# A change to a kernel

A Trainium2 kernel in Tile. Each change is traced through the code before it is run; then its result is given, and at the end why.

## The inputs

From the reference program:

~~~python
D_MODEL = 1024
BATCH = 1
SEQ = 512
DEPTH = 1
D_MIX = D_MODEL
D_RNN = D_MIX // 2
RNN_BLOCKS = 8
RNN_BW = D_RNN // RNN_BLOCKS
CONV_W = 4
RG_C = 8.0
D_ATT = D_MIX - D_RNN
HEAD_DIM = 64
N_HEADS = D_ATT // HEAD_DIM
Q_BLOCK = 128
D_FF = 2816
N_IN = 2 * D_RNN + 3 * D_ATT
EPS = 1e-6
kernel_name = "hybrid_rglru_stickbreaking_macaron"
_drawn_inputs = setup_inputs
def setup_inputs(seed: int = 0) -> dict:
    key = jax.random.key(seed)
    ks = jax.random.split(key, 24)
    f32 = jnp.float32
    def nrm(k, shape, scale):
        return jax.random.normal(k, shape, f32) * scale
    def gain(k, n):
        return 1.0 + 0.02 * jax.random.normal(k, (DEPTH, n), f32)
    a_base = jax.random.uniform(ks[13], (DEPTH, D_RNN), f32, 0.9, 0.999)
    s = a_base ** (1.0 / RG_C)
    rg_lambda = jnp.log(s) - jnp.log1p(-s)
    return {
        "x": nrm(ks[0], (BATCH, SEQ, D_MODEL), 1.0),
        "ffn1_norm": gain(ks[1], D_MODEL),
        "ffn1_w_gate": nrm(ks[2], (DEPTH, D_MODEL, D_FF), D_MODEL ** -0.5),
        "ffn1_w_up": nrm(ks[3], (DEPTH, D_MODEL, D_FF), D_MODEL ** -0.5),
        "ffn1_w_down": nrm(ks[4], (DEPTH, D_FF, D_MODEL), D_FF ** -0.5),
        "mix_norm": gain(ks[5], D_MODEL),
        "w_in": nrm(ks[6], (DEPTH, D_MODEL, N_IN), D_MODEL ** -0.5),
        "conv_w": nrm(ks[7], (DEPTH, CONV_W, D_RNN), CONV_W ** -0.5),
        "conv_b": nrm(ks[8], (DEPTH, D_RNN), 0.01),
        "rg_w_a": nrm(ks[9], (DEPTH, RNN_BLOCKS, RNN_BW, RNN_BW), RNN_BW ** -0.5),
        "rg_b_a": nrm(ks[10], (DEPTH, D_RNN), 0.01),
        "rg_w_x": nrm(ks[11], (DEPTH, RNN_BLOCKS, RNN_BW, RNN_BW), RNN_BW ** -0.5),
        "rg_b_x": nrm(ks[12], (DEPTH, D_RNN), 0.01),
        "rg_lambda": rg_lambda,
        "q_norm": gain(ks[14], HEAD_DIM),
        "k_norm": gain(ks[15], HEAD_DIM),
        "rnn_out_norm": gain(ks[16], D_RNN),
        "attn_out_norm": gain(ks[17], D_ATT),
        "w_out": nrm(ks[18], (DEPTH, D_MIX, D_MODEL), D_MIX ** -0.5),
        "ffn2_norm": gain(ks[19], D_MODEL),
        "ffn2_w_gate": nrm(ks[20], (DEPTH, D_MODEL, D_FF), D_MODEL ** -0.5),
        "ffn2_w_up": nrm(ks[21], (DEPTH, D_MODEL, D_FF), D_MODEL ** -0.5),
        "ffn2_w_down": nrm(ks[22], (DEPTH, D_FF, D_MODEL), D_FF ** -0.5),
    }
def setup_inputs(seed=0):
    import zlib
    import numpy as np
    out = dict(_drawn_inputs(seed))
    spreads = {}
    factors = {'ffn1_norm': 5.355,
     'mix_norm': 2.892,
     'rg_b_a': 64.0,
     'rg_b_x': 64.0,
     'q_norm': 8.0,
     'k_norm': 8.0,
     'rnn_out_norm': 133.124,
     'attn_out_norm': 137.052,
     'ffn2_norm': 30.559,
     'conv_b': 6.765}
    for name, (base, spread) in spreads.items():
        noise = np.random.default_rng([zlib.crc32(name.encode()), seed]).standard_normal(out[name].shape)
        drawn = base * np.exp(spread * noise) if base else spread * noise
        out[name] = __import__('jax').numpy.asarray(drawn.astype(out[name].dtype))
    for name, factor in factors.items():
        out[name] = (out[name] * factor).astype(out[name].dtype)
    return out
~~~

## The kernel

This version passes the check below.

~~~python
from contextlib import ExitStack, nullcontext
import concourse.bass as bass
import concourse.tile as tile
from concourse import mybir
from concourse.masks import make_identity
from concourse._compat import with_exitstack
F32 = mybir.dt.float32
F32R = mybir.dt.float32r
BF16 = mybir.dt.bfloat16
AF = mybir.ActivationFunctionType
ALU = mybir.AluOpType
PSUM = bass.MemoryType.PSUM
P = 128
T = 512
D = 1024
KD = D // P
DFF = 2816
NF = DFF // P
DR = 512
NJ = DR // P
NB = T // P
HD = 64
NH = 8
EPS = 1e-6
RG_C = 8.0
PLAIN = 6
CHUNKS = [6, 6, 6, 4]
TH = T // 2
WARM = 9
STEPS = "ZFZFZWZFWZWFZWZPWZFWZWZPWZFWZWPWFCWFPCCSCR"
C_G1, C_GM, C_G2 = 0, 8, 16
C_CW, C_CB, C_BA, C_BX, C_LAM = 24, 40, 44, 48, 52
C_RN, C_AN, C_QN, C_KN = 56, 60, 64, 65
NVEC = 66
@with_exitstack
def hybrid_layer_kernel(
    ctx: ExitStack,
    tc: tile.TileContext,
    xT: bass.AP,
    vecs: bass.AP,
    wg1: bass.AP,
    wu1: bass.AP,
    wd1: bass.AP,
    w_rg: bass.AP,
    w_qkv: bass.AP,
    w_gate: bass.AP,
    w_out: bass.AP,
    wg2: bass.AP,
    wu2: bass.AP,
    wd2: bass.AP,
    out: bass.AP,
):
    nc = tc.nc
    const = ctx.enter_context(tc.tile_pool(name="const", bufs=1))
    wpool = ctx.enter_context(tc.tile_pool(name="wpool", bufs=3))
    xpool = ctx.enter_context(tc.tile_pool(name="xpool", bufs=1))
    stat = ctx.enter_context(tc.tile_pool(name="stat", bufs=2))
    banks = {}
    def psum(name, **tags):
        if banks:
            banks.pop("stack").close()
        banks["stack"] = ExitStack()
        banks["pool"] = banks["stack"].enter_context(
            tc.tile_pool(name=f"ps_{name}", bufs=1, space=PSUM, reuse_waits="tile")
        )
        banks["tags"] = tags
    def f32(ap):
        return ap.bitcast(F32)
    def bank(name, tag="b"):
        return banks["pool"].tile([P, T], F32, tag=tag, name=name, bufs=banks["tags"][tag])
    mhalf = const.tile([P, 8], F32, tag="mhalf", name="mhalf")
    nc.vector.memset(mhalf, -0.5)
    vec = const.tile([P, NVEC], F32, tag="vec", name="vec")
    nc.scalar.dma_start(vec, vecs)
    warm = const.tile([P, 8], F32, tag="warm", name="warm")
    nc.scalar.activation(warm, mhalf, AF.Sigmoid)
    ones = const.tile([P, P], F32, tag="ones", name="ones")
    nc.vector.memset(ones, 1.0)
    ident = const.tile([P, P], F32, tag="ident", name="ident")
    make_identity(nc, ident)
    fut = const.tile([P, P], F32, tag="fut", name="fut")
    nc.vector.memset(fut, 0.0)
    nc.gpsimd.affine_select(
        out=fut, in_=fut, pattern=[[-1, P]], compare_op=ALU.is_gt, fill=-1e30, base=0, channel_multiplier=1
    )
    halves_b = []
    for src, n in ((ident, "ident_b"), (fut, "fut_b")):
        t = const.tile([P, 2, P], BF16, tag=n, name=n)
        for half in range(2):
            for to in range(2):
                nc.vector.tensor_copy(t[to * HD : (to + 1) * HD, half, :], src[half * HD : (half + 1) * HD, :])
        halves_b.append(t)
    ident_b, fut_b = halves_b
    x = [xpool.tile([P, T], F32, tag=f"x{k}", name=f"x{k}") for k in range(KD)]
    def weights(src, name, n=KD * P, rows=1):
        raw = wpool.tile([P, n], F32, tag="wr", name=f"r_{name}")
        nc.sync.dma_start(raw if rows == 1 else raw.rearrange("p (k m) -> p k m", k=rows), src)
        return parts(raw, name, n)
    def parts(raw, name, n):
        hi = wpool.tile([P, n], F32R, tag="wh", name=f"h_{name}", bufs=4)
        nc.scalar.copy(hi, raw)
        lo = wpool.tile([P, n], F32R, tag="wl", name=f"l_{name}", bufs=4)
        nc.vector.tensor_sub(lo, raw, f32(hi))
        return hi, lo
    def weights_early(*args):
        with tc.high_priority(offset=200):
            return weights(*args)
    def mm3(out_, wh, wl, ah, al, start, stop):
        nc.tensor.matmul(out_, wh, ah, start=start, stop=False)
        nc.tensor.matmul(out_, wh, al, start=False, stop=False)
        return nc.tensor.matmul(out_, wl, ah, start=False, stop=stop)
    class Normed:
        def __init__(self, name):
            self.name = name
            self.h, self.l = {}, {}
            self.acc = None
        def add(self, xk, gain, j):
            n = self.name
            h = xpool.tile([P, T], F32R, tag="xh", name=f"xh_{n}{j}", bufs=8)
            high = nc.scalar.activation(h, xk, AF.Copy, scale=gain)
            l = xpool.tile([P, T], F32R, tag="xl", name=f"xl_{n}{j}", bufs=8)
            nc.vector.scalar_tensor_tensor(
                l, xk, gain, f32(h), op0=ALU.mult, op1=ALU.subtract
            )
            self.h[j], self.l[j] = h, l
            return high
        def square(self, xk, j, engine=None):
            n = self.name
            if self.acc is None:
                self.acc = stat.tile([P, T], F32, tag="sqa", name=f"sqa_{n}", bufs=1)
                nc.scalar.activation(self.acc, xk, AF.Square)
            else:
                sq = stat.tile([P, T], F32, tag="sq", name=f"sq_{n}{j}")
                nc.scalar.activation(sq, xk, AF.Square)
                (engine or nc.gpsimd).tensor_add(self.acc, self.acc, sq)
        def rsqrt(self, dim, tag="y"):
            n = self.name
            pt = self.pt = bank(f"pst_{n}", tag)
            for b in range(NB):
                self.summed = nc.tensor.matmul(
                    pt[:, b : b + 1],
                    self.acc[:, b * P : (b + 1) * P],
                    ones[:, 0:1],
                    start=True,
                    stop=True,
                )
            m = stat.tile([P, NB], F32, tag="m", name=f"m_{n}")
            nc.vector.tensor_scalar(
                m, pt[:, 0:NB], 1.0 / dim, EPS, op0=ALU.mult, op1=ALU.add
            )
            r = stat.tile([P, NB], F32, tag="r", name=f"r_{n}")
            nc.gpsimd.tensor_tensor(r, m, mhalf[:, 0:NB], op=ALU.pow)
            self.r = r
        def spread(self, same=False):
            n, r = self.name, self.r
            pt = self.pt if same else bank(f"psr_{n}", "y")
            for b in range(NB):
                self.spreading = nc.tensor.transpose(
                    pt[:, b * P : (b + 1) * P], r[:, b : b + 1].to_broadcast([P, P]), ident
                )
            rb = stat.tile([P, T], F32, tag="rb", name=f"rb_{n}", bufs=1)
            nc.scalar.copy(rb, pt)
            self.rb = rb
    B11, B21, B22, T1, T2, T3, T4 = range(7)
    def ffn(name, xn, wg, wu, wd, first, done):
        def products(f, between=None, tag="b"):
            n = f"{name}{f}"
            c = f % 2 * KD * P
            gh, gl = weights(wg[f // 2][:, c : c + KD * P], f"g{n}")
            uh, ul = weights(wu[f // 2][:, c : c + KD * P], f"u{n}")
            pg, pu = (bank(f"{p}{n}", tag) for p in ("pg", "pu"))
            each = ((pg, gh, gl), (pu, uh, ul))
            order = [(e, k) for e in each for k in range(KD)]
            if f == 0:
                order = [(e, k) for k in range(KD) for e in each]
            for i, ((pt, wh, wl), k) in enumerate(order):
                s = slice(k * P, (k + 1) * P)
                mm3(pt, wh[:, s], wl[:, s], xn.h[k], xn.l[k], k == 0, k == KD - 1)
                if between and i == KD - 1:
                    between()
            return pg, pu
        if first:
            ahead = first()
            ahead.append(products(len(ahead), tag="y"))
        else:
            ahead = [products(0), products(1)]
            xn.rsqrt(D)
            ahead.append(products(len(ahead), xn.spread, "y"))
        rb = xn.rb
        with tc.tile_pool(name=f"ffn_{name}", bufs=1, reuse_waits="tile") as fp:
            def flat(ap):
                return ap.rearrange("p c t -> p (c t)")
            def pair_tiles(p):
                n = f"{name}{p}"
                g = fp.tile([P, 4, TH], F32, tag="g", name=f"gg{n}", bufs=2)
                u = fp.tile([P, 4, TH], F32, tag="u", name=f"uu{n}")
                return g, u
            def split(u, p, i):
                n = f"{name}{p}"
                h = fp.tile([P, 2, T], F32R, tag=f"hh{i}", name=f"hh{n}")
                l = fp.tile([P, 2, T], F32R, tag=f"hl{i}", name=f"hl{n}")
                for t in range(2):
                    src = flat(u[:, 2 * t : 2 * t + 2, :])
                    nc.scalar.copy(h[:, t, :], src)
                    nc.vector.tensor_sub(l[:, t, :], src, f32(h[:, t, :]))
                return [(h[:, t, :], l[:, t, :]) for t in range(2)]
            def plain(p, i):
                g, u = pair_tiles(p)
                for t in range(2):
                    f = 2 * p + t
                    if f == len(ahead):
                        ahead.append(products(f))
                    gg, uu = flat(g[:, 2 * t : 2 * t + 2, :]), flat(u[:, 2 * t : 2 * t + 2, :])
                    pg, pu = ahead[f]
                    nc.vector.tensor_mul(gg, pg, rb)
                    nc.scalar.activation(gg, gg, AF.Silu)
                    nc.vector.tensor_mul(uu, pu, rb)
                    last = nc.vector.tensor_mul(uu, uu, gg)
                    if f < PLAIN - 2:
                        plain.last = last
                return split(u, p, i)
            held = {}
            def operands():
                extra = [6]
                def tiles(n):
                    if extra[0]:
                        extra[0] -= 1
                        i = extra[0]
                        return [fp.tile([P, 2, TH], F32R, tag=f"x{c}{i}", name=f"x{c}_{n}") for c in "hl"]
                    return [
                        xpool.tile([P, 2, TH], F32R, tag=f"x{c}", name=f"x{c}_{n}", bufs=8) for c in "hl"
                    ]
                for k in range(KD // 2):
                    n = f"s{name}{k}"
                    b = fp.tile([P, 8, TH], F32, tag="b", name=f"b{n}")
                    for kk, o in ((2 * k, b[:, 0:2, :][:, ::-1, :]), (2 * k + 1, b[:, 2:4, :])):
                        h, l = (f32(p[kk]).rearrange("p (c t) -> p c t", c=2) for p in (xn.h, xn.l))
                        nc.vector.tensor_add(o, h, l)
                        nc.vector.tensor_mul(o, o, rb.rearrange("p (c t) -> p c t", c=2))
                    nc.vector.tensor_sub(
                        b[:, 4:8:2, :], b[:, 1:4:2, :], b[:, 0:1, :].to_broadcast([P, 2, TH])
                    )
                    for o, t, m in ((5, 4, 3), (7, 5, 2)):
                        nc.vector.scalar_tensor_tensor(
                            b[:, o, :], b[:, t, :], -1.0, b[:, m, :], op0=ALU.mult, op1=ALU.subtract
                        )
                    for s in (B11, B22, T2, T4):
                        if s == T4 and k % 2:
                            h, l, o = *operands.last, 1
                        else:
                            h, l = tiles(f"{n}_{s}")
                            o = 0
                        w = 1 if s == T4 else 2
                        if w == 1:
                            operands.last = h, l
                        src = b[:, s + 1 : s + 1 + w, :]
                        nc.scalar.copy(h[:, o : o + w, :], src)
                        nc.vector.tensor_sub(l[:, o : o + w, :], src, f32(h[:, o : o + w, :]))
                        for i in range(w):
                            held[k, s + i] = h[:, o + i, :], l[:, o + i, :]
            def matrix(w, c, p):
                n = f"{c}{name}{p}"
                q = 4 * P
                raw = fp.tile([P, 4, q], F32, tag="raw", name=f"r{n}", bufs=3)
                nc.sync.dma_start(raw, w[p].rearrange("p (s w) -> p s w", s=4))
                sums = fp.tile([P, 3, q], F32, tag="sums", name=f"s{n}", bufs=2)
                with tc.issue_after(plain.last.ins):
                    nc.vector.tensor_add(sums[:, 1, :], raw[:, 2, :], raw[:, 0, :])
                s1 = raw[:, 0, :]
                nc.vector.tensor_add(s1, s1, raw[:, 1, :])
                nc.vector.tensor_add(sums[:, 0, :], raw[:, 2, :], s1)
                nc.vector.tensor_add(sums[:, 2, :], raw[:, 3, :], sums[:, 0, :])
                groups = [
                    [raw[:, 2:4, :]],
                    [sums[:, 0:1, :], raw[:, 0:1, :]],
                    [sums[:, 1:3, :]],
                    [raw[:, 1:2, :]],
                ]
                ws = []
                def get(group):
                    if group < len(ws):
                        return ws[group]
                    width = sum(a.shape[1] for a in groups[group]) * q
                    hi = wpool.tile([P, width], F32R, tag="wh", name=f"h_{n}{group}", bufs=4)
                    lo = wpool.tile([P, width], F32R, tag="wl", name=f"l_{n}{group}", bufs=4)
                    o = 0
                    for a in groups[group]:
                        a = flat(a)
                        to = slice(o, o + a.shape[1])
                        nc.scalar.copy(hi[:, to], a)
                        nc.vector.tensor_sub(lo[:, to], a, f32(hi[:, to]))
                        o += a.shape[1]
                    ws.append((hi, lo))
                    return hi, lo
                px, py = (bank(f"p{i}{n}", "b")[:, :TH] for i in "xy")
                def product(pt, group, half, b, start):
                    wh, wl = get(group)
                    for k in range(KD // 2):
                        s = slice((half * 4 + k) * P, (half * 4 + k + 1) * P)
                        bh, bl = held[k, b]
                        for i, (l, r) in enumerate(((wh, bh), (wh, bl), (wl, bh))):
                            nc.tensor.matmul(
                                pt, l[:, s], r, start=start and k == 0 and i == 0,
                                stop=k == KD // 2 - 1 and i == 2, skip_group_check=True,
                            )
                return [
                    (px, 0, 0, B11, True), (py, 0, 1, B21, True),
                    (px, 1, 0, T2, False), (py, 1, 1, T1, True),
                    (px, 2, 0, T3, False), (py, 2, 1, B22, False),
                    (px, 3, 0, T4, False),
                ], product
            def fast(p, i):
                g, u = pair_tiles(p)
                def keep(o, c):
                    def after(pt):
                        nc.scalar.copy(o[:, c, :], pt)
                    return after
                def add(o, c):
                    def after(pt):
                        nc.vector.tensor_add(o[:, c, :], pt, o[:, c, :])
                    return after
                def last_gate(pt):
                    nc.scalar.activation(g[:, 2, :], pt, AF.Silu, scale=-1.0)
                both = {}
                for c, w, o, end in (("g", wg, g, last_gate), ("u", wu, u, keep(u, 2))):
                    after = [keep(o, 0), add(o, 0), keep(o, 1), keep(o, 3), add(o, 3), add(o, 1), end]
                    steps, product = matrix(w, c, p)
                    both[c] = [(product, *z) for z in zip(steps, after)]
                for c in "g0 g1 u0 u1 g2 g3 u2 u3 g4 g5 u4 g6 u5 u6".split():
                    product, step, after = both[c[0]][int(c[1])]
                    product(*step)
                    after(step[0])
                    if c == "g5":
                        nc.scalar.activation(flat(g[:, 0:2, :]), flat(g[:, 0:2, :]), AF.Silu)
                        nc.scalar.activation(g[:, 3, :], g[:, 3, :], AF.Silu, scale=-1.0)
                nc.vector.tensor_mul(u[:, 0:2, :], u[:, 0:2, :], g[:, 0:2, :])
                nc.vector.scalar_tensor_tensor(
                    u[:, 2:4, :], u[:, 2:4, :], -1.0, g[:, 2:4, :], op0=ALU.mult, op1=ALU.mult
                )
                return split(u, p, i)
            f0 = 0
            for nf in CHUNKS:
                hs = []
                for i in range(nf // 2):
                    p = f0 // 2 + i
                    hs += (plain if 2 * p < PLAIN else fast)(p, i)
                last = f0 + nf == NF
                for k in range(KD):
                    n = f"{name}{f0}_{k}"
                    per = 2 if last else 1
                    if k % per == 0:
                        src = wd[k : k + per, :, f0 * P : (f0 + nf) * P].rearrange("k p m -> p k m")
                        two = weights(src, f"d{n}", per * nf * P, per)
                    wh, wl = (w[:, k % per * nf * P : (k % per + 1) * nf * P] for w in two)
                    cuts = (0, 3 * P, T) if last and done is None and k == KD - 1 else (0, T)
                    for t0, t1 in zip(cuts, cuts[1:]):
                        t = slice(t0, t1)
                        pt = bank(f"pd{n}_{t0}", "y")
                        for i in range(nf):
                            s = slice(i * P, (i + 1) * P)
                            mm3(pt[:, t], wh[:, s], wl[:, s], hs[i][0][:, t], hs[i][1][:, t], i == 0, i == nf - 1)
                        nc.vector.scalar_tensor_tensor(
                            x[k][:, t], pt[:, t], 0.5, x[k][:, t], op0=ALU.mult, op1=ALU.add
                        )
                        if last and done is None:
                            nc.sync.dma_start(out[:, k, t], x[k][:, t])
                    if last and done is not None:
                        done(k)
                if f0 == 0:
                    operands()
                f0 += nf
    psum("ffn_a", b=4, y=4)
    pt = bank("warm")
    for _ in range(WARM):
        nc.tensor.matmul(pt[:, :P], ones, ones, start=True, stop=True)
    n1 = Normed("a")
    def first_products():
        with tc.tile_pool(name="first", bufs=1, reuse_waits="tile") as fi:
            ws = [(w, f) for f in range(3) for w in (wg1, wu1)]
            raw, hi, lo, pts = [], [], [], []
            last = None
            for i in range(len(ws)):
                raw.append(fi.tile([P, KD * P], F32, tag=f"wr{i}", name=f"first_r{i}"))
                hi.append(fi.tile([P, KD * P], F32R, tag=f"wh{i}", name=f"first_h{i}"))
                lo.append(fi.tile([P, KD * P], F32R, tag=f"wl{i}", name=f"first_l{i}"))
                pts.append(bank(f"first_p{i}", "by"[i // 4]))
            for kk in range(KD // 2):
                s = slice(2 * kk * P, (2 * kk + 2) * P)
                nc.sync.dma_start(x[2 * kk], xT[:, 2 * kk, :])
                for i, (w, f) in enumerate(ws):
                    nc.sync.dma_start(raw[i][:, s], w[f // 2][:, f % 2 * KD * P :][:, s])
                nc.sync.dma_start(x[2 * kk + 1], xT[:, 2 * kk + 1, :])
            for kk in range(KD // 2):
                s = slice(2 * kk * P, (2 * kk + 2) * P)
                ks = (2 * kk, 2 * kk + 1)
                for k in ks:
                    n1.add(x[k], vec[:, C_G1 + k : C_G1 + k + 1], k)
                    if k == ks[0]:
                        for i in range(len(ws)):
                            if i == 0 or kk == 0 and i % 2 == 0:
                                nc.vector.tensor_copy(hi[i][:, s], raw[i][:, s])
                            else:
                                copied = nc.scalar.copy(hi[i][:, s], raw[i][:, s])
                                last = copied if kk == 1 else last
                        for i in range(len(ws)):
                            nc.vector.tensor_sub(lo[i][:, s], raw[i][:, s], f32(hi[i][:, s]))
                if kk == KD // 2 - 2:
                    with tc.issue_after(last.ins):
                        for k in range(KD):
                            n1.square(x[k], k, nc.vector)
                for k in ks:
                    s = slice(k * P, (k + 1) * P)
                    if k == KD - 1:
                        n1.rsqrt(D)
                    for wp, xp in ((hi, n1.h), (hi, n1.l), (lo, n1.h)):
                        if k == KD - 1 and wp is lo:
                            n1.spread()
                        for i in range(len(ws)):
                            nc.tensor.matmul(
                                pts[i],
                                wp[i][:, s],
                                xp[k],
                                start=k == 0 and wp is hi and xp is n1.h,
                                stop=k == KD - 1 and wp is lo,
                            )
        return [(pts[i], pts[i + 1]) for i in range(0, len(ws), 2)]
    nm = Normed("m")
    def into(norm, c, squares=True):
        def done(k):
            done.last = norm.add(x[k], vec[:, c + k : c + k + 1], k)
            if squares:
                norm.square(x[k], k)
        return done
    ffn("a", n1, wg1, wu1, wd1, first_products, into(nm, C_GM))
    psum("mix", b=6, y=2)
    mix = ctx.enter_context(ExitStack())
    mp = mix.enter_context(tc.tile_pool(name="mix", bufs=2, reuse_waits="tile"))
    lam = vec[:, C_LAM : C_LAM + NJ]
    sm = [mp.tile([P, NJ], F32, tag=f"lam{i}", name=f"lam{i}", bufs=1) for i in range(5)]
    nc.scalar.activation(sm[0], lam, AF.Abs)
    nc.scalar.activation(sm[0], sm[0], AF.Sigmoid, scale=-1.0)
    nc.vector.tensor_scalar(sm[1], sm[0], -1.0, 2.0, op0=ALU.mult, op1=ALU.add)
    nc.vector.reciprocal(sm[1], sm[1])
    nc.vector.tensor_mul(sm[1], sm[1], sm[0])
    nc.vector.tensor_mul(sm[2], sm[1], sm[1])
    nc.vector.tensor_scalar(sm[3], sm[2], 1.0 / 17, 1.0 / 15, op0=ALU.mult, op1=ALU.add)
    for d in (13, 11, 9, 7, 5, 3, 1):
        nc.vector.tensor_mul(sm[3], sm[3], sm[2])
        nc.vector.tensor_scalar_add(sm[3], sm[3], 1.0 / d)
    nc.vector.tensor_mul(sm[3], sm[3], sm[1])
    nc.vector.tensor_scalar(sm[4], lam, -1.0, 0.0, op0=ALU.mult, op1=ALU.max)
    nc.vector.scalar_tensor_tensor(sm[4], sm[3], 2.0, sm[4], op0=ALU.mult, op1=ALU.add)
    half_c = mp.tile([P, NJ], F32, tag="half_c", name="half_c", bufs=1)
    nc.vector.tensor_scalar_mul(half_c, sm[4], RG_C / 2)
    neg_c = mp.tile([P, NJ], F32, tag="neg_c", name="neg_c", bufs=1)
    nc.vector.tensor_scalar_mul(neg_c, sm[4], -RG_C)
    gq = mp.tile([P, 1], F32, tag="gq", name="gq", bufs=1)
    nc.vector.tensor_scalar_mul(gq, vec[:, C_QN : C_QN + 1], HD**-0.5)
    gk = vec[:, C_KN : C_KN + 1]
    def weights_gate():
        raw = wpool.tile([P, NJ * P], F32, tag="wr", name="gate_r")
        nc.sync.dma_start(raw, w_gate)
        hi = rp.tile([P, NJ * P], F32R, tag="gate_h", name="gate_h", bufs=1)
        nc.scalar.copy(hi, raw)
        lo = rp.tile([P, NJ * P], F32R, tag="gate_l", name="gate_l", bufs=1)
        nc.vector.tensor_sub(lo, raw, f32(hi))
        return hi, lo
    def v1(c):
        return vec[:, c : c + 1]
    rnn = ExitStack()
    rp = rnn.enter_context(tc.tile_pool(name="rnn", bufs=1, reuse_waits="tile"))
    tau = rp.tile([P, NJ, T], F32, tag="tau", name="tau")
    dec = rp.tile([P, NJ, T], F32, tag="dec", name="dec")
    ix, gel, conv, box = [], [], [], {}
    def project(j, between=None):
        ws = [weights_early(w_rg[c], f"{n}{j}") for c, n in ((j, "xr"), (NJ + j, "ga"))]
        pts = [bank(f"p{n}{j}", "y" if (j, n) == (0, "ga") else "b") for n in ("xr", "ga")]
        order = [(i, k) for i in range(2) for k in range(KD)]
        if j == 0:
            order = [(i, k) for k in range(KD) for i in range(2)]
        for i, k in order:
            s = slice(k * P, (k + 1) * P)
            (wh, wl), ks = ws[i], [kk for ii, kk in order if ii == i]
            mm3(pts[i], wh[:, s], wl[:, s], nm.h[k], nm.l[k], k == ks[0], k == ks[-1])
            if between and (i, k) == order[KD - 1]:
                between()
        return pts
    def convolve(j, pr, pg):
        xr = rp.tile([P, T + 3], F32, tag="xr", name=f"xr{j}")
        nc.vector.memset(xr[:, 0:3], 0.0)
        nc.vector.tensor_mul(xr[:, 3:], pr, nm.rb)
        g = rp.tile([P, T], F32, tag=f"gel{j}", name=f"gel{j}")
        nc.vector.tensor_mul(g, pg, nm.rb)
        xc = rp.tile([P, T], F32, tag="xc", name=f"xc{j}", bufs=2)
        nc.gpsimd.tensor_scalar(
            xc, xr[:, 3:], v1(C_CW + 3 * NJ + j), v1(C_CB + j), op0=ALU.mult, op1=ALU.add
        )
        for w in range(3):
            nc.vector.scalar_tensor_tensor(
                xc, xr[:, w : w + T], v1(C_CW + w * NJ + j), xc, op0=ALU.mult, op1=ALU.add
            )
        xch = rp.tile([P, T], F32R, tag="xch", name=f"xch{j}", bufs=2)
        nc.scalar.copy(xch, xc)
        xcl = rp.tile([P, T], F32R, tag="xcl", name=f"xcl{j}", bufs=2)
        nc.vector.tensor_sub(xcl, xc, f32(xch))
        conv.append((xc, xch, xcl))
        g2 = rp.tile([P, T], F32, tag="g2", name=f"g2{j}")
        nc.scalar.activation(g2, g, AF.Square)
        k0 = 2.0 * (2.0 / 3.141592653589793) ** 0.5
        engine = nc.vector if j == NJ - 1 else nc.gpsimd
        engine.tensor_scalar(g2, g2, k0 * 0.044715, k0, op0=ALU.mult, op1=ALU.add)
        engine.tensor_mul(g2, g2, g)
        box["gelu"] = nc.scalar.activation(g2, g2, AF.Sigmoid)
        nc.gpsimd.tensor_mul(g, g, g2)
        gel.append(g)
    def gate(j, after=None):
        xc, xch, xcl = conv[j]
        s = slice(j * P, (j + 1) * P)
        pts = [bank(f"pa{j}_{half}", "y") for half in range(2)]
        halves = [slice(half * HD, (half + 1) * HD) for half in range(2)]
        with tc.issue_after(after.ins) if after else nullcontext():
            for n, (w, y) in enumerate(((gate_h, xch), (gate_h, xcl), (gate_l, xch))):
                for pt, rows in zip(pts, halves):
                    box["gated"] = nc.tensor.matmul(pt, w[rows, s], y[rows, :], start=n == 0, stop=n == 2)
        i = rp.tile([P, T], F32, tag=f"ix{j}", name=f"ix{j}")
        for pt, own, other in zip(pts, halves, halves[::-1]):
            nc.scalar.activation(dec[own, j, :], pt[own, :], AF.Sigmoid, bias=vec[own, C_BA + j : C_BA + j + 1])
            box["gate"] = nc.scalar.activation(
                i[own, :], pt[other, :], AF.Sigmoid, bias=vec[other, C_BX + j : C_BX + j + 1]
            )
        with tc.issue_after(box["gelu"].ins):
            box["tanh"] = nc.scalar.activation(tau[:, j, :], dec[:, j, :], AF.Tanh, scale=half_c[:, j : j + 1])
        nc.gpsimd.tensor_mul(i, i, xc)
        ix.append(i)
    yrh, yrl = [], []
    yn = Normed("r")
    def recur():
        with tc.issue_after(box["tanh"].ins):
            for j in range(NJ):
                last = nc.scalar.activation(dec[:, j, :], dec[:, j, :], AF.Exp, scale=neg_c[:, j : j + 1])
        with tc.issue_after(last.ins):
            for j in range(NJ):
                last = nc.scalar.activation(tau[:, j, :], tau[:, j, :], AF.Sqrt)
        with tc.issue_after(last.ins):
            nc.scalar.activation(warm, mhalf, AF.Sigmoid)
        for j in range(NJ):
            nc.vector.tensor_mul(ix[j], ix[j], tau[:, j, :])
            nc.vector.scalar_tensor_tensor(
                ix[j], dec[:, j, :], 1.0, ix[j], op0=ALU.add, op1=ALU.mult
            )
            nc.vector.tensor_tensor_scan(
                tau[:, j, :], dec[:, j, :], ix[j], 0.0, op0=ALU.mult, op1=ALU.add
            )
            nc.vector.tensor_mul(gel[j], gel[j], tau[:, j, :])
            yn.square(gel[j], j, nc.vector)
    def rnn_out():
        yn.spread(same=True)
        for j in range(NJ):
            nc.vector.tensor_mul(gel[j], gel[j], yn.rb)
            h = xpool.tile([P, T], F32R, tag="xh", name=f"yrh{j}", bufs=8)
            nc.scalar.activation(h, gel[j], AF.Copy, scale=v1(C_RN + j))
            l = xpool.tile([P, T], F32R, tag="xl", name=f"yrl{j}", bufs=8)
            nc.vector.scalar_tensor_tensor(
                l, gel[j], v1(C_RN + j), f32(h), op0=ALU.mult, op1=ALU.subtract
            )
            yrh.append(h)
            yrl.append(l)
    def weights_out(k, c, n):
        src = w_out[k : k + n, :, c * DR : (c + 1) * DR].rearrange("k p m -> p k m")
        wh, wl = weights_early(src, f"o{c}_{k}", n * DR, n)
        return [[p[:, i * DR : (i + 1) * DR] for p in (wh, wl)] for i in range(n)]
    qkT = {}
    for n in "qk":
        for p in "hl":
            qkT[n + p] = mp.tile([P, NJ, T], F32R, tag=f"{n}T{p}", name=f"{n}T{p}", bufs=1)
    v = []
    def project_qkv(c, n, between):
        pts = [bank(f"p{n}{b}", "y" if n == "v" and b > 1 else "b") for b in range(NB)]
        done, after = 0, None
        for kk in range(KD // 2):
            wh, wl = (weights if n == "v" and kk == 0 else weights_early)(w_qkv[c, kk], f"{n}{kk}")
            ks = (2 * kk, 2 * kk + 1)
            order = [(k, b) for k in ks for b in range(NB)]
            if kk == KD // 2 - 1 or n == "v" and kk == 0:
                order = [(k, b) for b in range(NB) for k in ks]
            for k, b in order:
                t = slice(b * P, (b + 1) * P)
                s = slice((k % 2) * DR, (k % 2 + 1) * DR)
                with tc.issue_after(after.ins) if after else nullcontext():
                    last = mm3(pts[b], nm.h[k][:, t], nm.l[k][:, t], wh[:, s], wl[:, s], k == 0, k == KD - 1)
                done += 1
                if done in between:
                    after = between[done](last) or after
        return pts
    def heads(ap):
        return ap.rearrange("p (h d) -> p h d", h=NH)
    def norm_heads(n, pts):
        nats = []
        for b in range(NB):
            rb = nm.r[:, b : b + 1]
            sq = rp.tile([P, DR], F32, tag="nsq", name=f"nsq{n}{b}", bufs=1)
            nc.scalar.activation(sq, pts[b], AF.Square, scale=rb)
            m = stat.tile([P, NH], F32, tag="m8", name=f"m8{n}{b}")
            nc.vector.tensor_reduce(m, heads(sq), axis=mybir.AxisListType.X, op=ALU.add)
            nc.vector.tensor_scalar(m, m, 1.0 / HD, EPS, op0=ALU.mult, op1=ALU.add)
            r = stat.tile([P, NH], F32, tag="r8", name=f"r8{n}{b}")
            nc.gpsimd.tensor_tensor(r, m, mhalf, op=ALU.pow)
            tag, bufs = ("nat", 3) if n == "q" else (("xch", "xcl")[b % 2], 2)
            nat = rp.tile([P, DR], F32, tag=tag, name=f"nat{n}{b}", bufs=bufs)
            nc.vector.scalar_tensor_tensor(
                heads(nat),
                heads(pts[b]),
                rb,
                r.unsqueeze(2).to_broadcast([P, NH, HD]),
                op0=ALU.mult,
                op1=ALU.mult,
            )
            nats.append(nat)
        return nats
    def turn(n, nats, blocks=range(NB), after=None):
        for b in blocks:
            nat = nats[b]
            pt = bank(f"pt{n}{b}")
            with tc.issue_after(after.ins) if after else nullcontext():
                for j in range(NJ):
                    s = slice(j * P, (j + 1) * P)
                    last = nc.tensor.transpose(pt[:, s], nat[:, s], ident)
            gain = gq if n == "q" else gk
            dh = qkT[n + "h"][:, :, b * P : (b + 1) * P]
            dl = qkT[n + "l"][:, :, b * P : (b + 1) * P]
            src = pt.rearrange("p (j t) -> p j t", j=NJ)
            nc.scalar.activation(dh, src, AF.Copy, scale=gain)
            nc.vector.scalar_tensor_tensor(
                dl, src, gain, f32(dh), op0=ALU.mult, op1=ALU.subtract
            )
        return last
    pj = [project(0)]
    nm.rsqrt(D)
    pj.append(project(1, nm.spread))
    gate_h, gate_l = weights_gate()
    convolve(0, *pj[0])
    convolve(1, *pj[1])
    pq = project_qkv(0, "q", {16: lambda last: gate(0), 28: lambda last: gate(1)})
    nq = norm_heads("q", pq)
    pj.append(project(2))
    convolve(2, *pj[2])
    turn("q", nq)
    pj.append(project(3, lambda: gate(2)))
    convolve(3, *pj[3])
    def gate_and_recur(last):
        gate(3, last)
        recur()
        return box["gated"]
    pk = project_qkv(1, "k", {3: gate_and_recur})
    first_out = weights_out(0, 0, 2)
    nk = norm_heads("k", pk)
    pv = project_qkv(
        2,
        "v",
        {
            10: lambda last: yn.rsqrt(DR, "b"),
            14: lambda last: rnn_out(),
            19: lambda last: turn("k", nk, (0, 1), last),
            21: lambda last: turn("k", nk, (2,), last),
            24: lambda last: turn("k", nk, (3,), last),
        },
    )
    for b in range(NB):
        rb = nm.r[:, b : b + 1]
        v.append(mp.tile([P, DR], F32, tag=f"v{b}", name=f"v{b}", bufs=1))
        nc.scalar.activation(v[b], pv[b], AF.Copy, scale=rb)
    rnn.close()
    psum("att", z=4, w=2, o=1, y=1)
    def weigh_out(pt, ws, yh, yl, js):
        wh, wl = ws
        for j in js:
            s = slice(j * P, (j + 1) * P)
            last = mm3(pt, wh[:, s], wl[:, s], yh[j], yl[j], j == 0, j == NJ - 1)
        return last
    W = 3 * P
    with tc.tile_pool(name="att", bufs=2, reuse_waits="tile") as ap:
        yah, yal = [], []
        na = Normed("t")
        marks = {}
        for qbs in ((3,), (2,), (1, 0)):
            w = sum(qb + 1 for qb in qbs) * P
            m = ap.tile([P, 2 * w], F32, tag=f"m{qbs[0]}", name=f"marks{qbs[0]}", bufs=1)
            nc.gpsimd.memset(m, 0.0)
            for head in range(2):
                c = head * w
                for qb in qbs:
                    c += (qb + 1) * P
                    if c < 2 * w:
                        nc.gpsimd.memset(m[:, c - 1 : c], 1.0)
            marks[qbs] = m
        last = []
        def step():
            return tc.issue_after(last[-1].ins) if last else nullcontext()
        def weigh(qbs, pair):
            pzs = [bank(f"pz{qbs[0]}_{h}", "z") for h in pair]
            col = 0
            for qb in qbs:
                n = (qb + 1) * P
                nn = max(n, 256)
                for a, b in (("qh", "kh"), ("qh", "kl"), ("ql", "kh")):
                    with step():
                        for i, h in enumerate(pair):
                            rows = slice(i * HD, (i + 1) * HD)
                            both = nc.tensor.matmul(
                                pzs[i][:, col : col + nn],
                                qkT[a][rows, h // 2, qb * P : (qb + 1) * P],
                                qkT[b][rows, h // 2, :nn],
                                start=a + b == "qhkh",
                                stop=False,
                            )
                    last.append(both)
                for half in range(2):
                    with step():
                        for i in range(2):
                            rows = slice(i * HD, (i + 1) * HD)
                            both = nc.tensor.matmul(
                                pzs[i][:, col + n - P : col + n],
                                ident_b[rows, half, :],
                                fut_b[rows, half, :],
                                start=False,
                                stop=half == 1,
                            )
                    last.append(both)
                col += n
            u = f"{qbs[0]}_{pair[0]}"
            s = ap.tile([P, 2, col], F32, tag="s", name=f"s{u}")
            be = ap.tile([P, 2, col], F32, tag="be", name=f"be{u}", bufs=3)
            rest = ap.tile([P, 2, col], F32, tag="rest", name=f"rest{u}", bufs=1)
            for i in range(2):
                left = nc.scalar.activation(s[:, i, :], pzs[i][:, :col], AF.Sigmoid, scale=-1.0)
            with tc.issue_after(left.ins):
                for i in range(2):
                    nc.scalar.activation(be[:, i, :], pzs[i][:, :col], AF.Sigmoid)
            flat = [t.rearrange("p h c -> p (h c)") for t in (s, be, rest)]
            n = 2 * col - 1
            nc.vector.tensor_tensor_scan(
                flat[2][:, :n][:, ::-1],
                flat[0][:, 1:][:, ::-1],
                marks[qbs][:, 1:][:, ::-1],
                1.0,
                op0=ALU.mult,
                op1=ALU.max,
            )
            nc.vector.tensor_mul(flat[1][:, :n], flat[1][:, :n], flat[2][:, :n])
            return be
        def turn_weights(qbs, be, ws):
            nb = sum(qb + 1 for qb in qbs)
            pws = [bank(f"pw{qbs[0]}_{i}", "w") for i in range(2)]
            for i, (pw, wt) in enumerate(zip(pws, ws)):
                with step():
                    for b in range(nb):
                        turned = nc.tensor.transpose(
                            pw[:, b * P : (b + 1) * P], be[:, i, b * P : (b + 1) * P], ident
                        )
                last.append(turned)
                c = 0
                for qb in qbs:
                    n = qb + 1
                    src = pw[:, c * P : (c + n) * P].rearrange("p (b q) -> p b q", b=n)
                    first = max(qb - 2, 0) * P
                    q = slice(qb * P - first, (qb + 1) * P - first)
                    to = wt[:, first : first + 4 * W].rearrange("p (b q) -> p b q", b=4)[:, :n, q]
                    nc.scalar.copy(to, src)
                    c += n
        def attend(pair, py, ws):
            for b in range(NB):
                with step():
                    for i, h in enumerate(pair):
                        both = nc.tensor.matmul(
                            py[i * HD : (i + 1) * HD, b * P :],
                            v[b][:, h * HD : (h + 1) * HD],
                            ws[i][:, b * W + b * P : b * W + T],
                            start=b == 0,
                            stop=b == NB - 1,
                        )
                last.append(both)
        def take(j, py):
            gain = v1(C_AN + j)
            h = xpool.tile([P, T], F32R, tag="xh", name=f"yah{j}", bufs=8)
            nc.scalar.activation(h, py, AF.Copy, scale=gain)
            l = xpool.tile([P, T], F32R, tag="xl", name=f"yal{j}", bufs=8)
            na.square(py, j, nc.vector)
            nc.vector.scalar_tensor_tensor(l, py, gain, f32(h), op0=ALU.mult, op1=ALU.subtract)
            yah.append(h)
            yal.append(l)
        pairs = [(h, h + 1) for h in range(0, NH, 2)]
        units = [(qbs, pair) for pair in pairs for qbs in ((3,), (2,), (1, 0))]
        scored, turned, ws, done_p = [], 0, {}, 0
        out_r, begun, pending = [], [], (first_out, [])
        def next_weights(c):
            if not pending[c]:
                pending[c].extend(weights_out((len(out_r), len(begun))[c], c, 2))
            return pending[c].pop(0)
        def begin(tag):
            w = next_weights(1)
            pt = bank(f"po1_{len(begun)}", tag)
            with step():
                last.append(weigh_out(pt, w, yah, yal, range(NJ - 1)))
            begun.append((pt, w))
        for what in STEPS:
            if what == "Z":
                scored.append(weigh(*units[len(scored)]))
            elif what == "W":
                qbs, pair = units[turned]
                if pair not in ws:
                    ws[pair] = [ap.tile([P, 4 * W + P], F32, tag="wt", name=f"wt{h}", bufs=4) for h in pair]
                turn_weights(qbs, scored[turned], ws[pair])
                turned += 1
            elif what == "F":
                w = next_weights(0)
                pt = bank(f"po0_{len(out_r)}", "w" if len(out_r) == 1 else "o")
                with step():
                    both = weigh_out(pt, w, yrh, yrl, range(NJ))
                last.append(both)
                k = len(out_r)
                out_r.append(ap.tile([P, T], F32, tag="yo", name=f"yr{k}", bufs=2))
                nc.scalar.copy(out_r[k], pt)
                nc.vector.tensor_add(x[k], out_r[k], x[k])
            elif what == "C":
                begin("z")
            elif what == "S":
                with step():
                    na.rsqrt(DR)
                last.append(na.summed)
            elif what == "R":
                with step():
                    na.spread()
                last.append(na.spreading)
            else:
                py = bank(f"py{done_p}", "y")
                attend(pairs[done_p], py, ws[pairs[done_p]])
                take(done_p, py)
                done_p += 1
        n2 = Normed("b")
        done = into(n2, C_G2, squares=False)
        for k in range(KD):
            if k == len(begun):
                begin("zw"[k % 2])
            pt, w = begun[k]
            with step():
                last.append(weigh_out(pt, w, yah, yal, [NJ - 1]))
            tmp = ap.tile([P, T], F32, tag="yo", name=f"yo{k}", bufs=2)
            nc.vector.tensor_mul(tmp, pt, na.rb)
            nc.vector.tensor_add(x[k], tmp, x[k])
            done(k)
        with tc.issue_after(done.last.ins):
            for k in range(KD):
                n2.square(x[k], k)
    mix.close()
    psum("ffn_b", y=4, b=4)
    ffn("b", n2, wg2, wu2, wd2, None, None)
    banks["stack"].close()
_INS = [
    "xT", "vecs", "wg1", "wu1", "wd1", "w_rg", "w_qkv", "w_gate", "w_out", "wg2", "wu2", "wd2",
]
def _layout(x, ffn1_norm, ffn1_w_gate, ffn1_w_up, ffn1_w_down, mix_norm, w_in,
            conv_w, conv_b, rg_w_a, rg_b_a, rg_w_x, rg_b_x, rg_lambda,
            q_norm, k_norm, rnn_out_norm, attn_out_norm, w_out,
            ffn2_norm, ffn2_w_gate, ffn2_w_up, ffn2_w_down):
    import numpy as np
    def cols(v):
        return np.asarray(v).reshape(-1, P).T
    def by_block(w):
        k, n = w.shape
        return w.reshape(k // P, P, n // P, P).transpose(2, 1, 0, 3).reshape(n // P, P, k)
    def by_pairs(w):
        o = by_block(w).reshape(NF, P, KD, P)
        o = np.concatenate([o[:, :, 0::2], o[:, :, 1::2]], axis=2).reshape(NF, P, KD * P)
        o = np.concatenate([o[1::2], o[0::2]], axis=2)
        b = by_block(w)
        o[: PLAIN // 2] = np.concatenate([b[0:PLAIN:2], b[1:PLAIN:2]], axis=2)
        return o
    w = np.asarray(w_in)[0]
    qkv = w[:, 2 * DR :].reshape(KD // 2, 2, P, 3, DR).transpose(3, 0, 2, 1, 4)
    def gates(a, x):
        a, x = np.asarray(a)[0], np.asarray(x)[0]
        o = np.empty((P, NJ, P), a.dtype)
        for n in range(2 * NJ):
            r = (n % 2) * HD
            o[r : r + HD, n // 2, r : r + HD] = a[n]
            o[r : r + HD, n // 2, HD - r : 2 * HD - r] = x[n]
        return o.reshape(P, NJ * P)
    def swapped(v):
        return np.asarray(v).reshape(-1, 2, HD)[:, ::-1].reshape(-1)
    vecs = np.concatenate(
        [
            cols(ffn1_norm[0]), cols(mix_norm[0]), cols(ffn2_norm[0]), cols(conv_w[0]),
            cols(conv_b[0]), cols(rg_b_a[0]), cols(swapped(rg_b_x[0])), cols(rg_lambda[0]),
            cols(rnn_out_norm[0]), cols(attn_out_norm[0]),
            cols(np.tile(np.asarray(q_norm[0]), 2)), cols(np.tile(np.asarray(k_norm[0]), 2)),
        ],
        axis=1,
    )
    a = {
        "xT": np.asarray(x)[0].T.reshape(KD, P, T).transpose(1, 0, 2),
        "vecs": vecs,
        "w_rg": by_block(w[:, : 2 * DR]),
        "w_qkv": qkv.reshape(3, KD // 2, P, 2 * DR),
        "w_gate": gates(rg_w_a, rg_w_x),
        "w_out": by_block(np.asarray(w_out)[0]),
        "wg1": by_pairs(np.asarray(ffn1_w_gate)[0]),
        "wu1": by_pairs(np.asarray(ffn1_w_up)[0]),
        "wd1": by_block(np.asarray(ffn1_w_down)[0]),
        "wg2": by_pairs(np.asarray(ffn2_w_gate)[0]),
        "wu2": by_pairs(np.asarray(ffn2_w_up)[0]),
        "wd2": by_block(np.asarray(ffn2_w_down)[0]),
    }
    return {n: np.ascontiguousarray(a[n]) for n in _INS}
def kernel(**inputs):
    import numpy as np
    import concourse.bacc as bacc
    from concourse.bass_utils import run_bass_kernel_spmd
    laid = _layout(**inputs)
    nc = bacc.Bacc("TRN2", target_bir_lowering=False, num_devices=1)
    arrays, args = {}, []
    for name in _INS:
        a = laid[name]
        arrays[f"in_{name}"] = a
        args.append(nc.dram_tensor(f"in_{name}", a.shape, mybir.dt.from_np(a.dtype), kind="ExternalInput").ap())
    args.append(nc.dram_tensor("out_yT", (P, KD, T), F32, kind="ExternalOutput").ap())
    with tile.TileContext(nc, schedule_with_timeline_sim=True) as tc:
        hybrid_layer_kernel(tc, *args)
    r = run_bass_kernel_spmd(nc, [arrays], core_ids=[0])
    y = np.asarray(r.results[0]["out_yT"])
    return np.ascontiguousarray(y.transpose(1, 0, 2).reshape(D, T).T.reshape(1, T, D))
~~~

## The check

Each version is built for the chip and then run in the instruction-level simulator with its race detector on. The run must end, and the outputs must be finite and agree with the reference within bounds. A version can fail by a data race, a semaphore race, a deadlock, NaN or inf, wrong values, a read of memory that it has not written, or a refusal by the build. The simulator fills memory that was never written with NaN and refuses most reads of bytes that still belong to an earlier tile. Tile gives a tile its slot at its first write; tiles of one tag take their slots in the order in which the code first writes them, while other ready work may be reordered; a deadlock over slots is found when the kernel is built. The race detector takes semaphore waits and drains, with what follows from them, as order. Queue order serves between TensorE's matmuls and transposes, except in the row-tile case below; on another engine it does not order a compute instruction's write after an earlier compute instruction's read, whatever the distance. It also counts as data races, when nothing orders them, two engines on one PSUM bank and 32-partition quadrant, reads included; two matmuls from different row tiles of one tiling mode into one bank and quadrant; and two Pool instructions in which different Q7 cores both read or both write the same 16 partitions, the cores being counted from each operand's start partition. A wait on an engine's compute instruction covers its earlier compute instructions. Most reads of SBUF or PSUM bytes last written under another tensor's name are refused, padding included.

## Change 1, to the kernel above

~~~diff
--- before.py
+++ after.py
@@ -26,6 +26,7 @@
 PLAIN = 6
 CHUNKS = [6, 6, 6, 4]
 TH = T // 2
+BETWEEN = (0, 2, 4, 6, 8, 10, 11, 12)
 WARM = 9
 STEPS = "ZFZFZWZFWZWFZWZPWZFWZWZPWZFWZWPWFCWFPCCSCR"
 C_G1, C_GM, C_G2 = 0, 8, 16
@@ -309,7 +310,7 @@
                     (px, 2, 0, T3, False), (py, 2, 1, B22, False),
                     (px, 3, 0, T4, False),
                 ], product
-            def fast(p, i):
+            def fast(p, i, between):
                 g, u = pair_tiles(p)
                 def keep(o, c):
                     def after(pt):
@@ -326,7 +327,10 @@
                     after = [keep(o, 0), add(o, 0), keep(o, 1), keep(o, 3), add(o, 3), add(o, 1), end]
                     steps, product = matrix(w, c, p)
                     both[c] = [(product, *z) for z in zip(steps, after)]
-                for c in "g0 g1 u0 u1 g2 g3 u2 u3 g4 g5 u4 g6 u5 u6".split():
+                between = iter(between)
+                for z, c in enumerate("g0 g1 u0 u1 g2 g3 u2 u3 g4 g5 u4 g6 u5 u6".split()):
+                    if z in BETWEEN:
+                        next(between, lambda: None)()
                     product, step, after = both[c[0]][int(c[1])]
                     product(*step)
                     after(step[0])
@@ -338,14 +342,11 @@
                     u[:, 2:4, :], u[:, 2:4, :], -1.0, g[:, 2:4, :], op0=ALU.mult, op1=ALU.mult
                 )
                 return split(u, p, i)
-            f0 = 0
-            for nf in CHUNKS:
-                hs = []
-                for i in range(nf // 2):
-                    p = f0 // 2 + i
-                    hs += (plain if 2 * p < PLAIN else fast)(p, i)
+            def down(f0, nf, hs):
                 last = f0 + nf == NF
-                for k in range(KD):
+                two = None
+                def block(k):
+                    nonlocal two
                     n = f"{name}{f0}_{k}"
                     per = 2 if last else 1
                     if k % per == 0:
@@ -366,9 +367,21 @@
                             nc.sync.dma_start(out[:, k, t], x[k][:, t])
                     if last and done is not None:
                         done(k)
-                if f0 == 0:
+                return [lambda k=k: block(k) for k in range(KD)]
+            f0, rest = 0, []
+            for nf in CHUNKS:
+                hs = []
+                for i in range(nf // 2):
+                    p = f0 // 2 + i
+                    hs += plain(p, i) if 2 * p < PLAIN else fast(p, i, rest)
+                rest = down(f0, nf, hs)
+                f0 += nf
+                if f0 <= PLAIN or f0 == NF:
+                    for step in rest:
+                        step()
+                    rest = []
+                if f0 == PLAIN:
                     operands()
-                f0 += nf
     psum("ffn_a", b=4, y=4)
     pt = bank("warm")
     for _ in range(WARM):
~~~

### Trace

1. Hunks in order.
   - `BETWEEN = (0, 2, 4, 6, 8, 10, 11, 12)`: eight positions in the 14-product order.
   - `fast(p, i, between)`: a new parameter.
   - Inside `fast`: `between = iter(between)`, and a call of `next(between, lambda: None)()` ahead of the products at those positions. The called blocks touch `wpool` tags wr/wh/wl, the "y" PSUM banks, `x[k]` and the `hh{i}`/`hl{i}` tiles.
   - The inline down loop becomes `down(f0, nf, hs)`, a list of eight closures with `two` shared by `nonlocal`.
   - The chunk loop: `rest` is kept for the next chunk, except when `f0 <= PLAIN or f0 == NF`; `operands()` runs at `f0 == PLAIN`.

2. Closures first: do they bind the right values? `lambda k=k: block(k)` binds k per item. `f0`, `nf` and `hs` are parameters of `down`, so the later `f0 += nf` does not alter them. `hs = []` rebinds in the caller and leaves the old list with the closure. `last` is local to `down`. With `per` equal to 1 in chunks 0 to 2, `two` is set on every call; in the last chunk `per` is 2 and the calls run in order. Binding is sound.

3. The chunk loop by hand. `CHUNKS = [6, 6, 6, 4]`.
   - Chunk 0, f0 = 0: p = 0, 1, 2 are plain since 2p < 6. f0 becomes 6, `6 <= PLAIN`, the eight blocks run, `rest = []`, then `operands()`. The order matches the old one.
   - Chunk 1, f0 = 6: p = 3, 4, 5 are fast with `rest = []`; each `next` yields the empty lambda. Then `rest = down(6, 6, hs)` and f0 = 12. Neither condition holds, so eight closures stay in `rest`.
   - Chunk 2, f0 = 12: p = 6, 7, 8 call `fast(p, i, rest)`.

4. How many blocks does each of those three calls take? `rest` is a list, from `return [lambda k=k: block(k) for k in range(KD)]`. `between = iter(between)` makes a fresh iterator on each call, and it is local to `fast`. Nothing removes items from `rest`, and the caller rebinds it only after the `i` loop. `BETWEEN` has eight members, all below 14. So `fast(6)` runs blocks 0..7, `fast(7)` runs blocks 0..7 again, and `fast(8)` runs them a third time. In chunk 3, p = 9 and 10 each run chunk 2's blocks, twice in all. Arithmetically, `x[k]` would receive the 0.5-scaled term of chunk 1 three times.

5. Does the repetition reach the end of the run, or do slots stop it first? The repeated blocks read `hs[i][0][:, t]` of chunk 1, which are the tiles of p = 3, 4, 5 with tags hh0, hh1, hh2. Pool `fp` has `bufs=1` and `split` passes no `bufs`, so each of these tags has one slot. Code order is: blocks in `fast(6)` read p = 3's hh0; `split(u, 6, 0)` creates and writes p = 6's hh0; blocks in `fast(7)` and `fast(8)` read p = 3's hh0 again. A tile's release depends on all its accessors. The write `nc.scalar.copy(h[:, t, :], src)` for p = 6 therefore needs the third replay's last read, which is issued inside `fast(8)`.

6. Could the replays be scheduled ahead of `split(6)`, since other ready work may move? This needs everything the replay in `fast(8)` requires to be free of `split(6)`.
   - Tag "u" has `bufs=1`. `split(6)` reads p = 6's u, so that tile is not released until hh0 is granted, and p = 7's u has no slot.
   - In `fast(7)`, u0's `keep(o, 0)` is the first write of p = 7's u: it cannot run. The product u0 itself can fill px and u1 can fill py, releasing group 0's weights. u2 writes px again after that unread evacuation, so it waits. Its wh tile (group 1) is held. u4 (px, group 2) waits behind it, and u6 (group 3) too. That is three wh tiles held, if their copies are made at all.
   - Tag "b" has four banks; `fast(7)` holds two for its u product that are not evacuated. The g banks do drain, because tag "g" has two buffers. `fast(8)` gets px and py for g, but its u banks need those of p = 7, so u0 in `fast(8)` waits and holds its group 0 wh tile.
   - Tag "wh" has `bufs=4`: three from `fast(7)` plus one from `fast(8)` make four held.

7. Which replay blocks come after that point? In `fast(8)`, blocks sit before positions 0, 2, 4, 6, 8, 10, 11 and 12, and u0 is at position 2. Blocks 2 to 7, at positions 4 to 12, first write their wh tile after u0's wh in code order. First writes within a tag keep that order, so these blocks wait for a wh slot. The loop is: block 2 of the third replay needs wh; wh needs the p = 7 and p = 8 u products; those need p = 7's u; that needs p = 6's u released by `split(6)`; that needs p = 3's hh0; and that needs block 2 of the third replay. The cycle does not depend on timing.

8. Remaining places briefly. One pass of the deferred blocks alone, in `fast(6)`, would close: all eight end in code order ahead of `split(6)`, "y" banks are independent of the "b" banks, and the blocks use TensorE, VectorE and DMA operands of the same kinds as before. Could the repeated tile names be refused? The name "warm" is already used both in `const` and for a PSUM bank in the passing kernel, so repetition of a name across tiles is at least accepted there. `done(k)` belongs to the last chunk, which runs immediately at `f0 == NF`, so it is not replayed.

9. Weighing. Two faults follow from the one unconsumed list: a threefold addition into `x[k]`, and a closed slot cycle between p = 3's hh0 and p = 6's. The cycle is found while the kernel is built, ahead of any number, and holds on every schedule. It would first arise in `ffn("a", ...)`. The forecast is a deadlock over slots; wrong values rank second, should the slots somehow be granted.

Verdict before the run: it deadlocks (chance of passing: 3 in 100).

### Result

The version deadlocked.

~~~text
DeadlockException: Deadlock detected!
Tile hha6_2170 (needed by I-2172, InstTensorCopy from kernel.py::205) is waiting for a slot of tag 'hh0' of pool 'ffn_a' (bufs=1); all of that tag's slots are held by hha3_1218.
Tile uua7_2177 (needed by I-2294, InstTensorCopy from kernel.py::317) is waiting for a slot of tag 'u' of pool 'ffn_a' (bufs=1); all of that tag's slots are held by uua6_1721.
Tile rua9_3099 (needed by I-3100, InstDMACopy from kernel.py::266) is waiting for a slot of tag 'raw' of pool 'ffn_a' (bufs=3); all of that tag's slots are held by rga8_2634, rga9_3090, rua8_2643.
Tile sga9_3092 (needed by I-3093, InstTensorTensor from kernel.py::269) is waiting for a slot of tag 'sums' of pool 'ffn_a' (bufs=2); all of that tag's slots are held by sga8_2636, sua8_2645.
Tile r_da6_5_2938 (needed by I-2939, InstDMACopy from kernel.py::98) is waiting for a slot of tag 'wr' of pool 'wpool' (bufs=3); all of that tag's slots are held by r_da6_2_2764, r_da6_3_2822, r_da6_4_2880.
Tile h_da6_2_2766 (needed by I-2767, InstTensorCopy from kernel.py::102) is waiting for a slot of tag 'wh' of pool 'wpool' (bufs=4); all of that tag's slots are held by h_ua71_2392, h_ua72_2508, h_ua73_2607, h_ua80_2734.
Tile pxua8_2650 (needed by I-2738, InstMatmult from kernel.py::303) is waiting for a slot of tag 'b' of pool 'ps_ffn_a' (bufs=4); all of that tag's slots are held by pxga8_2641, pxua7_2194, pyga8_2642, pyua7_2195.
If the tiles on a line above must be live at the same time, raise bufs= for their tag or give some of them another tag.
  line 939, in kernel: with tile.TileContext(nc, schedule_with_timeline_sim=True) as tc:
~~~

## Trying a fix

Step 7 found this cycle, from the list that step 4 follows. The message shows both ends: `hha6_2170` waits on `hha3_1218`; `h_da6_2_2766` waits on `h_ua71_2392`, `h_ua72_2508`, `h_ua73_2607` and `h_ua80_2734`. A repair must make each block run once.

~~~diff
--- before.py
+++ after.py
@@ -368,5 +368,5 @@
                     if last and done is not None:
                         done(k)
-                return [lambda k=k: block(k) for k in range(KD)]
+                return iter([lambda k=k: block(k) for k in range(KD)])
             f0, rest = 0, []
             for nf in CHUNKS:
~~~

`iter(between)` on an iterator returns that same iterator, so `fast(6)` takes all eight blocks and `fast(9)` the next chunk's eight; later calls get the empty lambda. The chunk-end loop still drains an iterator. Each block then precedes the `split` that reuses its tiles. The new risk is the four `wh` slots shared with held groups: at the sixth-group copy u2, d6, g3 and d7 are live, but u5 has already used u2 in code order. Remaining doubt is a race hidden by the deadlock. Chance of passing: 88 in 100.

The patched version passed the check.

The run confirms that the shared iterator builds, ends and gives right values; the patched version was not run on a chip. It cures the fault and gives up no interleaving of the change. `rest = iter(down(f0, nf, hs))` in the chunk loop would serve too. The forecast's "sixth-group copy" is misnamed: `groups` has four entries, and product u6 takes the copy of group 3.

## Why change 1 failed

Tile releases a tile only after all its accessors, each `hh{i}` tag has one slot by the code, and the check has a tag's first writes follow code order. So the last read of a chunk's `hh{i}` tile must come before the next `split` writes that tag. In change 1 the third replay reads `hha3` after the `split` for p = 6 in code order, and it cannot be moved ahead, because its `wh` tiles wait for u products that need that `split` to be done. In the passing kernel every block ran inline, once, before the next chunk's `split`.

On a chip. The build stops while the instructions are being ordered, so no program exists and nothing reaches a chip.

The trace in hindsight. Step 4 decided it, finding that `iter(between)` consumes nothing from `rest`, and steps 5 to 7 carried that to the slot cycle; these hold. The message settles the doubt left in step 6, "if their copies are made at all": all three were made.

The second fault, chunk 1's term added to `x[k]` three times, was not run, since the build stopped first. The patched version does not have it, because its one iterator gives each block one execution. Step 8's view that one deferred pass closes agrees with the patched version, which passed.

To carry over. When inline work becomes a list of closures handed to several later calls, check whether a call consumes the list or only iterates a fresh iterator over it. Then check the reads of a `bufs=1` tile that come, in code order, after the next first write of that tag. Such a read can still be scheduled ahead of the write if nothing that it needs, slots of other tags included, waits for that write; otherwise the slots close a cycle.
